# A change to a kernel

A Trainium2 kernel in Tile for eight cores. Each change is traced through the code before it is run; then its result is given, and at the end why.

## The inputs

From the reference program:

~~~python
D_MODEL = 1024
BATCH = 1
SEQ = 512
DEPTH = 2
CHUNK = 64
N_EVEN = (DEPTH + 1) // 2
N_ODD = DEPTH // 2
D_MIX = D_MODEL
D_A = D_MIX // 2
A_HEADS = 8
A_HEAD_DIM = D_A // A_HEADS
A_CONV = 4
LRU_C = 8.0
D_B = D_MIX // 2
B_GROUPS = 8
B_GROUP_DIM = D_B // B_GROUPS
SGU_BLOCK = 128
N_HEADS = 16
HEAD_DIM = D_MODEL // N_HEADS
N_PREV_CHUNKS = 8
BAND = (N_PREV_CHUNKS + 1) * CHUNK
MAX_REL = 256
N_REL = 2 * MAX_REL + 1
D_FF = 2752
FFN_CONV = 3
EPS = 1e-6
NEG_INF = -1e30
kernel_name = "hybrid_rglru_sgu_bandattn_convffn"
~~~

The reference program's inputs, by name, type and shape, before any split over the cores:

~~~text
x: bfloat16 [1, 512, 1024]
norm_ab: bfloat16 [1, 1024]
w_in_ab: bfloat16 [1, 1024, 2048]
lru_conv_w: bfloat16 [1, 4, 512]
lru_conv_b: bfloat16 [1, 512]
lru_gate_r_w: bfloat16 [1, 8, 64, 64]
lru_gate_r_b: bfloat16 [1, 512]
lru_gate_i_w: bfloat16 [1, 8, 64, 64]
lru_gate_i_b: bfloat16 [1, 512]
lru_lambda: bfloat16 [1, 512]
sgu_ln_g: bfloat16 [1, 512]
sgu_ln_b: bfloat16 [1, 512]
sgu_w: bfloat16 [1, 8, 128, 128]
sgu_b: bfloat16 [1, 8, 128]
w_out_ab: bfloat16 [1, 1024, 1024]
norm_attn: bfloat16 [1, 1024]
w_qkv: bfloat16 [1, 1024, 3072]
rel_bias: bfloat16 [1, 16, 513]
w_o: bfloat16 [1, 1024, 1024]
norm_ffn: bfloat16 [2, 1024]
ffn_w_up: bfloat16 [2, 1024, 5504]
ffn_conv_w: bfloat16 [2, 3, 5504]
ffn_conv_b: bfloat16 [2, 5504]
ffn_w_down: bfloat16 [2, 2752, 1024]
norm_final: bfloat16 [1024]
~~~

## The kernel

This version passes the check below. Parts that the changes do not touch are left out, as marked.

~~~python
from concourse import mybir
import concourse.bass as bass
from concourse.masks import make_identity
ALL8 = ("core_a", "core_b", "hbm")
GROUPS = [list(range(8))]
PIECES = [(0, 256), (256, 512)]
T = 512
KT = 8
FF = 344
FFT = [128, 128, 88]
PAD = 4
LRU_C = 8.0
EPS = 1e-6
BF = mybir.dt.bfloat16
F16 = mybir.dt.float16
F32 = mybir.dt.float32
F32R = mybir.dt.float32r
I32 = mybir.dt.int32
AF = mybir.ActivationFunctionType
ALU = mybir.AluOpType
AX = mybir.AxisListType
def input_shard_spec():
# ... lines 23 to 42 left out
class K:
    def __init__(self, tc, ins, outs):
        self.tc = tc
        self.nc = tc.nc
        self.ins = {k: v[:] for k, v in ins.items()}
        self.out = outs[0]
    def rstd(self, out, ms):
        self.nc.gpsimd.tensor_tensor(out, ms, self.powc[:, 0:1].broadcast_to(list(ms.shape)), ALU.pow)
    def row_diag(self, j, rstd):
        nt = (PIECES[j][1] - PIECES[j][0]) // 128
        dg = self.work.tile([128, nt, 128], F32R, tag="dg", name="dg")
        for t in range(nt):
            self.nc.vector.tensor_scalar(dg[:, t, :], self.ident[:], rstd[:, t : t + 1], None, ALU.mult)
        return dg
    def row_bcast(self, rb, j, dg, tag="misc", bufs=2):
        nc = self.nc
        s, e = PIECES[j]
        n = e - s
        psb = self.ps.tile([128, n], F32, tag=tag, bufs=bufs, name="psb")
        for t in range(n // 128):
            nc.tensor.matmul(
                psb[:, t * 128 : (t + 1) * 128], lhsT=self.ones_r[:], rhs=dg[:, t, :], start=True, stop=True
            )
        nc.scalar.copy(rb[:, PAD + s : PAD + e], psb[:])
    def load(self):
        nc, ins = self.nc, self.ins
        W = self.wpool
        dma = nc.sync.dma_start
        x = ins["x"][0]
        self.xin = W.tile([128, 4, 1024], BF, name="xin")
        self.w_in = W.tile([128, KT, 256], BF, name="w_in")
        self.w_in16 = W.tile([128, KT, 256], F16, name="w_in16")
        self.w_out = W.tile([128, KT, 128], BF, name="w_out")
        self.w_o = W.tile([128, KT, 128], BF, name="w_o")
        self.w_qkv = W.tile([128, KT, 3, 128], BF, name="w_qkv")
        self.w_up = [W.tile([128, KT, 2, FF], BF, name=f"w_up{l}") for l in range(2)]
        self.w_dn = [W.tile([128, 3, KT, 128], BF, name=f"w_dn{l}") for l in range(2)]
        self.xs = W.tile([128, 4, 128], BF, name="xs")
        self.prA = W.tile([8, 128], BF, name="prA")
        self.prN = W.tile([8, 128], BF, name="prN")
        self.prB = W.tile([4, 128], BF, name="prB")
        self.prC = W.tile([16, FF], BF, name="prC")
        self.gates = W.tile([65, 2, 64], BF, name="gates")
        self.sguw = W.tile([128, 128], BF, name="sguw")
        self.bsrow = W.tile([1, 128], BF, name="bsrow")
        self.lnb_b = W.tile([128, 64], BF, name="lnb_b")
        self.relraw = W.tile([2, 513], BF, name="relraw")
        self.reltab = W.tile([2, 640], BF, name="reltab")
        self.relr = W.tile([128, 2, 512], BF, name="relr")
        self.relw = W.tile([128, 2, 512], BF, name="relw")
        prA, prB = self.prA, self.prB
        adma = nc.scalar.dma_start
        nc.vector.memset(prA[:], 0.0)
        g = nc.gpsimd.dma_start
        g(out=prA[0:4, 0:64], in_=ins["lru_conv_w"][0])
        g(out=prA[4:5, 0:64], in_=ins["lru_conv_b"])
# ... lines 99 to 119 left out
        wo = ins["w_out_ab"][0]
        dma(out=self.w_out[0:64, :, :], in_=wo[0:512, :].rearrange("(r p) c -> p r c", p=64))
        dma(out=self.w_out[64:128, :, :], in_=wo[512:1024, :].rearrange("(r p) c -> p r c", p=64))
        self.load_up(0, 0)
        dma(out=prB[0:1, :], in_=ins["norm_attn"])
# ... lines 125 to 131 left out
    def load2(self):
        ins = self.ins
        g = self.nc.gpsimd.dma_start
        g(out=self.gates[64:65, 1, :], in_=ins["lru_gate_i_b"])
        g(out=self.sguw[:], in_=ins["sgu_w"][0, 0])
        g(out=self.bsrow[:], in_=ins["sgu_b"][0])
        g(out=self.lnb_b[:], in_=ins["sgu_ln_b"].broadcast_to([128, 64]))
    def load_rel(self):
        nc = self.nc
        nc.gpsimd.tensor_copy(self.reltab[:, 255:639], self.relraw[:, 512:128:-1])
        nc.gpsimd.tensor_copy(self.reltab[:, 0:255], self.relraw[:, 512:513].broadcast_to([2, 255]))
        scr = nc.dram_tensor("rel_scratch", [2, 640], BF)
        nc.sync.dma_start(out=scr[:, 0:639], in_=self.reltab[:, 0:639])
        for h in range(2):
            nc.sync.dma_start(out=self.relr[:, h, :], in_=bass.AP(scr, h * 640, [[1, 128], [1, 512]]))
        self.flip = self.wpool.tile([128, 128], BF, name="flip")
        nc.gpsimd.memset(self.flip[:], 0.0)
        nc.gpsimd.affine_select(
            out=self.flip[:], in_=self.flip[:], compare_op=ALU.not_equal, fill=1.0, base=-127,
            pattern=[[1, 128]], channel_multiplier=1,
        )
    def gated(self, after, **kw):
        d = self.nc.sync.dma_start(**kw)
        if after is not None:
            self.tc.add_manual_dep(
                d.ins, after.ins.name,
                mybir.DependencyInfo(mybir.DependencyClass.Sync, mybir.DependencyReason.DATA),
                reason="keep bulk loads behind the exchange",
            )
        return d
    def load_up(self, l, g, after=None):
        self.gated(
            after,
            out=self.w_up[l][:, :, g, :],
            in_=self.ins["ffn_w_up"][l, :, bass.ds(self.pid * FF + 2752 * g, FF)].rearrange(
                "(t p) c -> p t c", p=128
            ),
        )
    def load_dn(self, l, after=None):
        wd = self.ins["ffn_w_down"][l].rearrange("(r q) c -> q r c", q=FF)
        for t in range(3):
            self.gated(
                after, out=self.w_dn[l][0 : FFT[t], t, :, :], in_=wd[t * 128 : t * 128 + FFT[t], :, :]
            )
    def load_wo(self, after=None):
        ins = self.ins
        self.gated(after, out=self.w_o[:], in_=ins["w_o"][0].rearrange("(r p) c -> p r c", p=128))
    def load_dn0(self, after):
        self.load_dn(0, after)
    def load_attn(self, after=None):
        nc, ins = self.nc, self.ins
        for s in range(3):
            self.gated(
                after,
                out=self.w_qkv[:, :, s, :],
                in_=ins["w_qkv"][0, :, bass.ds(self.pid * 128 + 1024 * s, 128)].rearrange(
                    "(t p) c -> p t c", p=128
                ),
            )
    def prep(self):
        nc = self.nc
        W = self.wpool
        self.ident = W.tile([128, 128], BF, name="ident")
        make_identity(nc, self.ident[:])
        self.zw = W.tile([128, 256], BF, name="zw")
        nc.vector.memset(self.zw[:], 0.0)
    def warm(self, count):
        if count:
            ps = self.ps.tile([128, 256], F32, tag="acc", bufs=2, name="pswarm")
            for _ in range(2 * count):
                self.nc.tensor.matmul(ps[:], lhsT=self.zw[:, 0:128], rhs=self.zw[:], start=True, stop=True)
    def prep_more(self):
        nc = self.nc
        W = self.wpool
        self.ident16 = W.tile([128, 128], F16, name="ident16")
        nc.vector.tensor_copy(self.ident16[:], self.ident[:])
        self.powc = W.tile([128, 1], F32, name="powc")
        nc.vector.memset(self.powc[:, 0:1], -0.5)
        self.tiny = W.tile([64, 1], F32, name="tiny")
        nc.vector.memset(self.tiny[:], 1e-30)
        self.ones = W.tile([1, 64], BF, name="ones")
        nc.vector.memset(self.ones[:], 1.0)
        self.mean1 = W.tile([128, 1], BF, name="mean1")
        nc.vector.memset(self.mean1[:], 1.0 / 1024)
        self.ones_r = W.tile([128, 128], F32R, name="ones_r")
        nc.vector.memset(self.ones_r[:].bitcast(F32), 1.0)
        self.xT = W.tile([128, KT, PAD + T], BF, name="xT")
        nc.vector.memset(self.xT[:, :, 0:PAD], 0.0)
        self.rb = [W.tile([128, PAD + T], F32, name=f"rb{i}") for i in range(2)]
        for b in self.rb:
            nc.vector.memset(b[:, 0:PAD], 0.0)
        self.ac = W.tile([65, T], F16, name="ac")
        nc.vector.memset(self.ac[64:65, :], 1.0)
        for st in range(2):
            nc.vector.memset(self.x_recv[st][0][:, :, 0:1], 0.0)
    def prep2(self):
        nc = self.nc
        W = self.wpool
        pst = self.ps.tile([128, 8], BF, tag="misc", bufs=2, name="pstn")
        nc.tensor.transpose(pst[:], self.prN[:], self.ident[0:8, 0:8])
        self.pn = W.tile([128, 8], F32, name="pn")
        nc.vector.tensor_copy(self.pn[:], pst[:])
    def fold(self, c0, c1):
        self.nc.vector.tensor_tensor(
            self.w_in16[:, :, c0:c1], self.w_in[:, :, c0:c1],
            self.pn[:].unsqueeze(2).broadcast_to([128, KT, c1 - c0]), ALU.mult,
        )
    def prep3(self):
        nc = self.nc
        W = self.wpool
        pst = self.ps.tile([128, 8], BF, tag="acc", bufs=2, name="pst")
        nc.tensor.transpose(pst[:], self.prA[:], self.ident[0:8, 0:8])
        self.pa = W.tile([128, 8], F32, name="pa")
        nc.vector.tensor_copy(self.pa[:], pst[:])
    def prep3_sp(self):
        nc, pa = self.nc, self.pa
        W = self.wpool
        sp = W.tile([64, 8], F32, name="sp")
        lam = pa[0:64, 5:6]
        nc.vector.tensor_scalar(sp[:, 0:1], lam, -1.0, None, ALU.mult)
        nc.vector.tensor_tensor(sp[:, 3:4], lam, sp[:, 0:1], ALU.min)
        nc.vector.tensor_scalar(sp[:, 4:5], sp[:, 0:1], 0.0, None, ALU.max)
        nc.scalar.activation(sp[:, 1:2], sp[:, 3:4], AF.Exp)
        nc.scalar.activation(sp[:, 2:3], sp[:, 1:2], AF.Ln, bias=1.0)
        nc.scalar.preload_act_table_set("gelu_apprx_tanh_and_others")
        self.sp = sp
    def prep3_tail(self):
        nc, sp = self.nc, self.sp
        nc.vector.tensor_tensor(sp[:, 6:7], sp[:, 4:5], sp[:, 2:3], ALU.add)
        nc.vector.tensor_scalar(sp[:, 5:6], sp[:, 6:7], 0.25 * LRU_C, None, ALU.mult)
        nc.vector.tensor_scalar(sp[:, 7:8], sp[:, 6:7], -0.5 * LRU_C, None, ALU.mult)
    def prep4(self):
        nc = self.nc
        W = self.wpool
        psw = self.ps.tile([128, 128], BF, tag="misc", bufs=2, name="psw")
        nc.tensor.transpose(psw[:], self.sguw[:], self.ident[:])
        self.swT = W.tile([128, 128], BF, name="swT")
        nc.vector.tensor_copy(self.swT[:], psw[:])
        nc.vector.memset(self.swT[64:128, 0:64], 0.0)
        psc = self.ps.tile([128, 128], F32, tag="misc", bufs=2, name="psc")
        nc.tensor.matmul(psc[64:128, :], lhsT=self.lnb_b[:], rhs=self.swT[:], start=True, stop=False)
        nc.tensor.matmul(
            psc[64:128, :], lhsT=self.ones[0:1, 0:64], rhs=self.bsrow[:], start=False, stop=True
        )
        self.sguC = W.tile([128, 128], F32, name="sguC")
        nc.vector.tensor_copy(self.sguC[64:128, :], psc[64:128, :])
    def prep_res(self):
        nc = self.nc
        self.xres = self.wpool.tile([128, T], F32, name="xres")
        psx = self.ps.tile([128, T], BF, tag="acc", bufs=2, name="psx")
        for t in range(4):
            nc.tensor.transpose(psx[:, t * 128 : (t + 1) * 128], self.xs[:, t, :], self.ident[:])
        nc.vector.tensor_copy(self.xres[:], psx[:])
        pst = self.ps.tile([128, 52], BF, tag="acc", bufs=2, name="pstb")
        for t in range(3):
            nc.tensor.transpose(
                pst[0 : FFT[t], t * 16 : (t + 1) * 16], self.prC[:, t * 128 : t * 128 + FFT[t]],
                self.ident[0:16, 0:16],
            )
        nc.tensor.transpose(pst[:, 48:52], self.prB[:], self.ident[0:4, 0:4])
        self.pc = self.wpool.tile([128, 52], F32, name="pc")
        nc.vector.tensor_copy(self.pc[:, 0:32], pst[:, 0:32])
        nc.vector.tensor_copy(self.pc[0 : FFT[2], 32:48], pst[0 : FFT[2], 32:48])
        nc.vector.tensor_copy(self.pc[:, 48:52], pst[:, 48:52])
        for r0, r1, c0, c1 in ((0, 128, 1, 32), (0, FFT[2], 33, 48)):
            v = self.pc[r0:r1, c0:c1:2]
            nc.vector.tensor_scalar(v, v, 0.5, None, ALU.mult)
    def prep_bias(self):
        nc = self.nc
        for h in range(2):
            psf = self.ps.tile([128, 512], F32, tag="up", bufs=4, name="psf")
            nc.tensor.matmul(psf[:], lhsT=self.flip[:], rhs=self.relr[:, h, :], start=True, stop=True)
            nc.scalar.activation(self.relw[:, h, :], psf[:], AF.Copy, scale=-1.0)
        nc.gpsimd.memset(self.relw[0:64, :, 448:512], 1e30)
    def first_sq(self, t, eng):
        nc = self.nc
        acc = self.ss0[:, t : t + 1]
        junk = self.work.tile([128, 1024], BF, tag="asb", name="junk")
        if eng == "a":
            nc.scalar.activation(junk[:], self.xin[:, t, :], AF.Square, scale=1.0 / 32, accum_out=acc)
        else:
            nc.vector.tensor_tensor_reduce(
                junk[:], self.xin[:, t, :], self.xin[:, t, :], 1.0 / 1024, 0.0, ALU.mult, ALU.add, acc
            )
    def first_rstd(self, j):
        t0, t1 = PIECES[j][0] // 128, PIECES[j][1] // 128
        ss = self.ss0[:, t0:t1]
        rstd = self.small.tile([128, t1 - t0], F32, tag="fn_r", name="rstd")
        self.nc.vector.tensor_scalar(ss, ss, EPS, None, ALU.add)
        self.rstd(rstd[:], ss)
        return rstd
    def first_T(self, j, tag, bufs):
# ... lines 324 to 329 left out
        for k0 in range(0, KT, kpb):
            pst = self.ps.tile([128, kpb, n], BF, tag=tag, bufs=bufs, name="pstx")
# ... lines 332 to 340 left out
    def mixer_mm(self, j, part):
        nc = self.nc
        s, e = PIECES[j]
        n = e - s
        nt = n // 128
        xT = self.xT
        if part == "v":
            ps = self.ps.tile([128, nt, 64], F32, tag="acc", bufs=2, name="psv")
            for t in range(nt):
                for k in range(KT):
                    nc.tensor.matmul(
                        ps[:, t, :],
                        lhsT=xT[:, k, PAD + s + t * 128 : PAD + s + (t + 1) * 128],
                        rhs=self.w_in16[:, k, 192:256],
                        start=k == 0,
                        stop=k == KT - 1,
                    )
        else:
            c0, c1, halo = (0, 128, 3) if part == "z" else (128, 192, 0)
            ps = self.ps.tile([128, n + halo], F32, tag="up", bufs=4, name="psz")
            for k in range(KT):
                nc.tensor.matmul(
                    ps[0 : c1 - c0, :], lhsT=self.w_in16[:, k, c0:c1], rhs=xT[:, k, PAD + s - halo : PAD + e],
                    start=k == 0, stop=k == KT - 1,
                )
        self.mx[j]["ps" + part] = ps
    def mixer_v(self, j, rstd):
        nc = self.nc
        s, e = PIECES[j]
        n = e - s
        nt = n // 128
        st = self.mx[j]
        W = self.work
        gv = W.tile([128, nt, 64], F32, tag="gv", name="gv")
        for t in range(nt):
            nc.scalar.activation(gv[:, t, :], st["psv"][:, t, :], AF.Gelu_apprx_tanh, scale=rstd[:, t : t + 1])
        st["gv"] = gv
    def mixer_ln(self, j):
        nc = self.nc
        nt = (PIECES[j][1] - PIECES[j][0]) // 128
        gv = self.mx[j]["gv"]
        lnst = self.keep.tile([128, nt, 6], F32, name=f"lnst{j}")
        for t in range(nt):
            nc.vector.bn_stats(lnst[:, t, :], gv[:, t, :])
        self.bcast(self.ln_recv[j][:], lnst[:].rearrange("p t f -> p (t f)"))
    def mixer_z(self, j):
        s, e = PIECES[j]
        z = self.work.tile([128, e - s + 3], F32, tag="mz", name="mz")
        self.nc.vector.tensor_tensor(z[:], self.mx[j]["psz"][:], self.rb[1][:, PAD + s - 3 : PAD + e], ALU.mult)
        self.mx[j]["z"] = z
    def mixer_conv(self, j):
        nc = self.nc
        s, e = PIECES[j]
        n = e - s
        st = self.mx[j]
        W = self.work
        pa, z = self.pa, st["z"]
        c = W.tile([64, n], F32, tag="cva", bufs=1, name="cva")
        nc.vector.tensor_scalar(c[:], z[0:64, 3 : 3 + n], pa[0:64, 3:4], pa[0:64, 4:5], ALU.mult, ALU.add)
        c2 = W.tile([64, n], F32, tag="cvb", bufs=1, name="cvb")
        nc.vector.scalar_tensor_tensor(c2[:], z[0:64, 2 : 2 + n], pa[0:64, 2:3], c[:], ALU.mult, ALU.add)
        c3 = W.tile([64, n], F32, tag="cvc", bufs=1, name="cvc")
        nc.vector.scalar_tensor_tensor(c3[:], z[0:64, 1 : 1 + n], pa[0:64, 1:2], c2[:], ALU.mult, ALU.add)
        self.mixer_ln(j)
        ac = self.ac
        nc.vector.scalar_tensor_tensor(ac[0:64, s:e], z[0:64, 0:n], pa[0:64, 0:1], c3[:], ALU.mult, ALU.add)
    def mixer_psr(self, j):
        s, e = PIECES[j]
        psr = self.ps.tile([64, 2, e - s], F32, tag="misc", bufs=2, name="psr")
        for g in range(2):
            self.nc.tensor.matmul(
                psr[:, g, :], lhsT=self.gates[:, g, :], rhs=self.ac[:, s:e], start=True, stop=True
            )
        self.mx[j]["psr"] = psr
    def mixer_gelu(self, j):
        nc = self.nc
        s, e = PIECES[j]
        n = e - s
        st = self.mx[j]
        W = self.work
        z = st["z"]
        gu = W.tile([128, n], F32, tag="gu", name="gu")
        nc.scalar.activation(gu[64:128, :], z[64:128, 3 : 3 + n], AF.Gelu_apprx_tanh)
        st.update(gu=gu)
    def mixer_gelu_a(self, j):
        nc = self.nc
        s, e = PIECES[j]
        n = e - s
        st = self.mx[j]
        W = self.work
        zg = W.tile([64, n], F32, tag="mzg", name="mzg")
        nc.vector.tensor_tensor(zg[:], st["psg"][0:64, :], self.rb[1][0:64, PAD + s : PAD + e], ALU.mult)
        ga = W.tile([64, n], F32, tag="ga", name="ga")
        nc.scalar.activation(ga[:], zg[:], AF.Gelu_apprx_tanh)
        st.update(ga=ga)
    def mixer_gates_a(self, j):
        nc = self.nc
        s, e = PIECES[j]
        n = e - s
        st = self.mx[j]
        W = self.work
        sp = self.sp
        psr = st["psr"]
        th = W.tile([64, 2, n], F32, tag="th", bufs=1, name="th")
        nc.scalar.activation(th[:], psr[:], AF.Tanh, scale=0.5)
        tt = W.tile([64, n], F32, tag="tt", bufs=1, name="tt")
        nc.scalar.activation(tt[:], th[:, 0, :], AF.Tanh, bias=sp[:, 5:6], scale=sp[:, 5:6])
        st.update(th=th, tt=tt)
    def mixer_gates_b(self, j):
        nc = self.nc
        s, e = PIECES[j]
        n = e - s
        st = self.mx[j]
        W = self.work
        sp = self.sp
        th, tt = st["th"], st["tt"]
        nc.scalar.preload_act_table_set("natural_log_exp_and_others")
        lg = W.tile([64, n], F32, tag="llg", bufs=1, name="llg")
        nc.scalar.activation(lg[:], tt[:], AF.Ln, bias=self.tiny[:], scale=0.25)
        a = W.tile([64, n], F32, tag="la", bufs=1, name="la")
        nc.scalar.activation(a[:], th[:, 0, :], AF.Exp, bias=sp[:, 7:8], scale=sp[:, 7:8])
        sq = W.tile([64, n], F32, tag="lsq", bufs=1, name="lsq")
        nc.scalar.activation(sq[:], lg[:], AF.Exp, scale=0.5)
        st.update(a=a, sq=sq)
    def mixer_ix(self, j):
        nc = self.nc
        s, e = PIECES[j]
        n = e - s
        st = self.mx[j]
        W = self.work
        th = st["th"]
        ix = W.tile([64, n], F32, tag="lix", bufs=1, name="lix")
        nc.vector.scalar_tensor_tensor(ix[:], th[:, 1, :], 1.0, self.ac[0:64, s:e], ALU.add, ALU.mult)
        st["ix"] = ix
    def mixer_scan(self, j):
        nc = self.nc
        s, e = PIECES[j]
        n = e - s
        st = self.mx[j]
        W = self.work
        a, sq, ix = st["a"], st["sq"], st["ix"]
        ia = W.tile([64, n], F32, tag="lia", bufs=1, name="lia")
        nc.vector.scalar_tensor_tensor(ia[:], a[:], 1.0, ix[:], ALU.add, ALU.mult)
        self.mixer_sgu_m(j)
        u = W.tile([64, n], F32, tag="lu", bufs=1, name="lu")
        nc.vector.tensor_tensor(u[:], ia[:], sq[:], ALU.mult)
        h = self.hs
        init = 0.0 if s == 0 else h[:, s - 1 : s]
        nc.vector.tensor_tensor_scan(h[:, s:e], a[:], u[:], init, ALU.mult, ALU.add)
        y = self.ypay[j]
        nc.vector.tensor_tensor(y[0:64, :], h[:, s:e], st["ga"][:], ALU.mult)
        self.bcast(self.y_recv[j][:], y)
    def mixer_sgu(self, j):
        nc = self.nc
        s, e = PIECES[j]
        n = e - s
        nt = n // 128
        W = self.work
        st = self.mx[j]
        mv = self.small.tile([128, nt, 2], F32, tag="mv", name="mv")
        rv = self.ln_recv[j][:].rearrange("p r (t f) -> p r t f", f=6)
        for t in range(nt):
            self.arrived = nc.vector.bn_aggr(mv[:, t, :], rv[:, :, t, :])
        rstd = self.small.tile([128, nt], F32, tag="lnr", name="lnr")
        nc.vector.tensor_scalar(rstd[:], mv[:, :, 1], EPS, None, ALU.add)
        self.rstd(rstd[:], rstd[:])
        st["ln"] = mv, rstd
    def mixer_vn(self, j):
        nc = self.nc
        s, e = PIECES[j]
        nt = (e - s) // 128
        st = self.mx[j]
        mv, rstd = st["ln"]
        vn = self.work.tile([128, nt, 64], F16, tag="vn", name="vn")
        for t in range(nt):
            nc.vector.tensor_scalar(
                vn[:, t, :], st["gv"][:, t, :], mv[:, t, 0:1], rstd[:, t : t + 1], ALU.subtract, ALU.mult
            )
        st["vn"] = vn
    def mixer_sgu_mm(self, j):
        nc = self.nc
        s, e = PIECES[j]
        n = e - s
        nt = n // 128
        W = self.work
        st = self.mx[j]
        vn = st["vn"]
        psm = self.ps.tile([128, n], F32, tag="misc", bufs=2, name="psm")
        for t in range(nt):
            nc.tensor.matmul(
                psm[64:128, t * 128 : (t + 1) * 128], lhsT=vn[:, t, :], rhs=self.swT[:], start=True, stop=True
            )
        st["psm"] = psm
    def mixer_sgu_m(self, j):
# ... lines 535 to 538 left out
        W = self.work
# ... lines 540 to 542 left out
        m = W.tile([128, n], F32, tag="sgm", name="sgm")
# ... lines 544 to 550 left out
        )
        nc.gpsimd.tensor_tensor(y[64:128, :], m[64:128, :], st["gu"][64:128, :], ALU.mult)
    def sem(self):
        self.nsem += 1
        return self.cc.sems[self.nsem - 1]
    def bcast(self, recv, src):
        sem = self.sem()
        self.cc.remote_dma_broadcast_einops(
            recv, src[:], remote_sem=sem, repeat="R p f -> S p R f"
        )
        trig = self.nc.cur_bb.bb.instructions[-1]
        self.cc.wait_inc(sem, 16, acquire=[recv])
        return trig
    def proj_out(self, j, recv, w):
        nc = self.nc
        s, e = PIECES[j]
        ps = self.ps.tile([128, e - s], F32, tag="acc", bufs=2, name="pso")
        for r in range(8):
            nc.tensor.matmul(ps[:], lhsT=w[:, r, :], rhs=recv[:, r, :], start=r == 0, stop=r == 7)
        return ps
    def resid(self, j, ps, stage, gcol):
        nc = self.nc
        s, e = PIECES[j]
        n = e - s
        xr = self.xres[:, s:e]
        nc.vector.tensor_tensor(xr, xr, ps[:], ALU.add)
        g = self.pc[:, gcol : gcol + 1]
        sq = self.work.tile([128, n], BF, tag="sq", name="sq")
        if stage == 0 and j == 0:
            nc.gpsimd.tensor_tensor(sq[:], xr, xr, ALU.mult)
        else:
            nc.scalar.activation(sq[:], xr, AF.Square)
        pay = self.xpay[stage][j]
        if stage < 3:
            nc.vector.tensor_scalar(pay[:, 0 : n // 2].bitcast(BF), xr, g, None, ALU.mult)
            return sq, None
        xg = self.work.tile([128, n], BF, tag="xgf", name="xgf")
        nc.vector.tensor_scalar(xg[:], xr, g, None, ALU.mult)
        return sq, xg
    def send_x(self, j, stage, sqxg):
        nc = self.nc
        sq, xg = sqxg
        s, e = PIECES[j]
        n = e - s
        nt = n // 128
        pay = self.xpay[stage][j]
        pss = self.ps.tile([128, nt], F32, tag="misc", bufs=2, name="pss")
        for t in range(nt):
            nc.tensor.matmul(
                pss[:, t : t + 1], lhsT=sq[:, t * 128 : (t + 1) * 128], rhs=self.mean1[:],
                start=True, stop=True,
            )
        if xg is not None:
            pst = self.ps.tile([128, n], BF, tag="misc", bufs=2, name="pstf")
            for t in range(nt):
                nc.tensor.transpose(
                    pst[:, t * 128 : (t + 1) * 128], xg[:, t * 128 : (t + 1) * 128], self.ident[:]
                )
            nc.scalar.copy(pay[:, 0 : n // 2].bitcast(BF), pst[:])
        nc.vector.tensor_scalar(pay[:, n // 2 : n // 2 + nt], pss[:], EPS / 8, None, ALU.add)
        return self.bcast(self.x_recv[stage][j][:, :, 1:], pay)
    def norm_stats(self, j, stage):
        nc = self.nc
        s, e = PIECES[j]
        n = e - s
        nt = n // 128
        recv = self.x_recv[stage][j]
        ss = self.small.tile([128, nt], F32, tag="nss", name="nss")
        self.arrived = nc.vector.tensor_reduce(
            ss[:], recv[:, :, 1 + n // 2 : 1 + n // 2 + nt].rearrange("p r t -> p t r"), AX.X, ALU.add
        )
        rstd = self.small.tile([128, nt], F32, tag="nrs", name="nrs")
        self.rstd(rstd[:], ss[:])
        return rstd
    def norm_in(self, j, stage):
        recv = self.x_recv[stage][j]
        rstd = self.norm_stats(j, stage)
        if j > 0 and stage != 1:
            m = (PIECES[j - 1][1] - PIECES[j - 1][0]) // 2
            self.nc.vector.tensor_copy(recv[:, :, 0:1], self.x_recv[stage][j - 1][:, :, m : m + 1])
        return rstd
    def ffn_up(self, l, stage, pending, bulk=None):
        nc = self.nc
        rb = self.rb[stage % 2]
        W = self.work
        items = [(j, t, g) for j in range(len(PIECES)) for t in range(3) for g in range(2)]
        st = {}
        trig = {}
        def col(t, g, i):
            m = FFT[t]
            c = t * 16 + ((3 * l + i) * 2 + g if i < 3 else 12 + 2 * l + g)
            return self.pc[0:m, c : c + 1]
        def mm(i):
            j, t, g = items[i]
            n = PIECES[j][1] - PIECES[j][0]
            m = FFT[t]
            ps = self.ps.tile([128, n + 2], F32, tag="up", bufs=4, name="psup")
            for k in range(KT):
                nc.tensor.matmul(
                    ps[0:m, :],
                    lhsT=self.w_up[l][:, k, g, t * 128 : t * 128 + m],
                    rhs=self.x_recv[stage][j][:, k, 0 : 1 + n // 2].bitcast(BF),
                    start=k == 0,
                    stop=k == KT - 1,
                )
            st["ps", i] = ps
        def scale(i):
            j, t, g = items[i]
            s, e = PIECES[j]
            n = e - s
            m = FFT[t]
            ps = st.pop(("ps", i))
            z = W.tile([128, n + 2], F16, tag="fz", bufs=4, name="fz")
            nc.vector.tensor_tensor(z[0:m, :], ps[0:m, :], rb[0:m, PAD + s - 2 : PAD + e], ALU.mult)
            a = W.tile([128, n], F16, tag="fa", name="fa")
            nc.scalar.activation(
                a[0:m, :], z[0:m, 2 : 2 + n], AF.Identity, bias=col(t, g, 3), scale=col(t, g, 2)
            )
            b = W.tile([128, n], F16, tag="fb", bufs=4, name="fb")
            nc.scalar.activation(b[0:m, :], z[0:m, 1 : 1 + n], AF.Copy, scale=col(t, g, 1))
            st["z", i] = (z, a, b, n)
        def tap(i):
            _, t, g = items[i]
            m = FFT[t]
            z, a, b, n = st["z", i]
            c0 = W.tile([128, n], F16, tag="fc0", bufs=3, name="fc0")
            nc.vector.scalar_tensor_tensor(
                c0[0:m, :], z[0:m, 0:n], col(t, g, 0), a[0:m, :], ALU.mult, ALU.add
            )
            st["c0", i] = c0
        def add(i):
            _, t, g = items[i]
            m = FFT[t]
            z, a, b, n = st.pop(("z", i))
            c0 = st.pop(("c0", i))
            c = W.tile([128, n], F16, tag=f"fd{g}", bufs=3, name="fd")
            eng = nc.gpsimd if g == 1 and i < len(items) - 1 else nc.vector
            eng.tensor_tensor(c[0:m, :], c0[0:m, :], b[0:m, :], ALU.add)
            st["c", i] = c
            if g == 0:
                th = W.tile([128, n], F32, tag="fth", name="fth")
                nc.scalar.activation(th[0:m, :], c[0:m, :], AF.Tanh, scale=0.5)
                st["th", i] = th
        def gate(i):
            _, t, g = items[i]
            m = FFT[t]
            th, gt = st.pop(("th", i)), st.pop(("c", i))
            sg = W.tile([128, 256], F16, tag="fsg", name="fsg")
            nc.vector.scalar_tensor_tensor(sg[0:m, :], th[0:m, :], 1.0, gt[0:m, :], ALU.add, ALU.mult)
            st["sg", i] = sg
        def hidden(i):
            j, t, g = items[i]
            m = FFT[t]
            sg, ut = st.pop(("sg", i)), st.pop(("c", i + 1))
            h = self.hpay[l][j][t]
            eng = nc.gpsimd if i < len(items) - 2 else nc.vector
            eng.tensor_tensor(h[:], sg[0:m, :], ut[0:m, :], ALU.mult)
            trig[j, t] = self.bcast(self.h_recv[l][j][t][:], h)
        n = len(items)
        r0 = self.norm_in(0, stage)
        bulk[0](self.arrived)
        r1 = dg = None
        for i in range(n + 2):
            if i < n:
                if i == 6:
                    self.row_bcast(rb, 1, dg)
                if i == 0:
                    pending[0]()
                mm(i)
                if i == 0:
                    self.row_bcast(rb, 0, self.row_diag(0, r0))
                if i == 1:
                    pending[1]()
                scale(i)
                if i == 0:
                    continue
            late = i >= n
            if i - 1 < n:
                tap(i - 1)
            if not late and i % 2 == 1 and i >= 3:
                gate(i - 3)
            if i - 1 < n:
                add(i - 1)
            if not late and i % 2 == 1 and i >= 3:
                hidden(i - 3)
            if late and i == n + 1:
                gate(n - 2)
                hidden(n - 2)
            if i == 2:
                r1 = self.norm_in(1, stage)
                bulk[1](self.arrived)
            if i == 3:
                dg = self.row_diag(1, r1)
        return trig
    def ffn_down(self, j, l, mid=None):
        nc = self.nc
        s, e = PIECES[j]
        n = e - s
        ps = self.ps.tile([128, n], F32, tag="acc", bufs=2, name="psd")
        for t in range(3):
            m = FFT[t]
            recv = self.h_recv[l][j][t]
            for r in range(8):
                nc.tensor.matmul(
                    ps[:], lhsT=self.w_dn[l][0:m, t, r, :], rhs=recv[:, r, :],
                    start=(t == 0 and r == 0), stop=(t == 2 and r == 7),
                )
            if t == 0 and mid is not None:
                mid()
        return ps
    def qk_mm(self, j, stage, mid=None):
        nc = self.nc
        n = PIECES[j][1] - PIECES[j][0]
        xg = self.x_recv[stage][j]
        pq = self.ps.tile([128, 2, n], F32, tag="acc", bufs=2, name="psqk")
        for i in range(2):
            for k in range(KT):
                nc.tensor.matmul(
                    pq[:, i, :], lhsT=self.w_qkv[:, k, i, :], rhs=xg[:, k, 1 : 1 + n // 2].bitcast(BF),
                    start=k == 0, stop=k == KT - 1,
                )
            if i == 0 and mid is not None:
                mid()
        return pq
    def qk_scale(self, j, stage, pq):
        nc = self.nc
        s, e = PIECES[j]
        rb = self.rb[stage % 2][:, PAD + s : PAD + e]
        nc.vector.scalar_tensor_tensor(self.qT[:, s:e], pq[:, 0, :], -0.125, rb, ALU.mult, ALU.mult)
        nc.vector.tensor_tensor(self.kT[:, s:e], pq[:, 1, :], rb, ALU.mult)
    def v_mm(self, j, stage, rstd):
# ... lines 782 to 784 left out
        for t in range(s // 128, e // 128):
            ps = self.ps.tile([128, 128], F32, tag="up", bufs=4, name="psv2")
# ... lines 787 to 793 left out
    def attn_scores(self, qt):
        nc = self.nc
        W = self.work
        w = (qt + 1) * 128
        mx = self.small.tile([128, 6], F32, tag="amx", bufs=4, name="amx")
        p = W.tile([128, 2, w], F16, tag=f"ap{qt}", bufs=1, name="ap")
        for h in range(2):
            hp = slice(h * 64, (h + 1) * 64)
            pss = self.ps.tile([128, w], F32, tag="up", bufs=4, name="pssc")
# ... lines 803 to 806 left out
            sb = W.tile([128, 512], F32, tag="asb", name="asb")
# ... lines 808 to 816 left out
    def attn_norm(self, pm):
        p, mx = pm
        self.nc.vector.reciprocal(mx[:, 4:6], mx[:, 2:4])
        for h in range(2):
            self.nc.vector.tensor_scalar(p[:, h, :], p[:, h, :], mx[:, 4 + h : 5 + h], None, ALU.mult)
    def attn_T(self, qt, pm, mid=None):
        nc = self.nc
        if mid is not None:
            mid()
        p, _ = pm
        w = (qt + 1) * 128
        out = []
        for h in range(2):
            pst = self.ps.tile([128, w], F16, tag="misc", bufs=2, name="pstp")
            for b in range(qt + 1):
                nc.tensor.transpose(
                    pst[:, b * 128 : (b + 1) * 128], p[:, h, b * 128 : (b + 1) * 128], self.ident16[:]
                )
            pt = self.work.tile([128, 512], F16, tag="apt", bufs=4, name="apt")
            if h == 0:
                nc.scalar.copy(pt[:, 0:w], pst[:])
            else:
                nc.vector.tensor_copy(pt[:, 0:w], pst[:])
            out.append(pt)
        return out
    def attn_pv(self, qt, pts):
        nc = self.nc
        pso = self.ps.tile([128, 128], F32, tag="acc", bufs=2, name="psov")
        for h in range(2):
            hp = slice(h * 64, (h + 1) * 64)
            for b in range(qt + 1):
                nc.tensor.matmul(
                    pso[hp, :], lhsT=self.vt[:, b, hp], rhs=pts[h][:, b * 128 : (b + 1) * 128],
                    start=b == 0, stop=b == qt,
                )
        j = next(j for j, (s, e) in enumerate(PIECES) if s <= qt * 128 < e)
        s, e = PIECES[j]
        nc.vector.tensor_copy(self.opay[j][:, qt * 128 - s : (qt + 1) * 128 - s], pso[:])
        if (qt + 1) * 128 == e:
            self.bcast(self.o_recv[j][:], self.opay[j])
    def final(self, j):
# ... lines 858 to 863 left out
        for t in range(nt):
            fo = self.work.tile([128, 8, 128], BF, tag="asb", name="fo")
# ... lines 866 to 871 left out
    def build(self):
        tc, nc = self.tc, self.nc
        NP = len(PIECES)
# ... lines 875 to 882 left out
        ):
            kp = self.keep
            ln = [e - s for s, e in PIECES]
            self.ln_recv = [kp.tile([128, 8, ln[j] // 128 * 6], F32, name=f"lnr{j}") for j in range(NP)]
            self.ypay = [kp.tile([128, ln[j]], F16, name=f"yp{j}") for j in range(NP)]
            self.y_recv = [kp.tile([128, 8, ln[j]], F16, name=f"yr{j}") for j in range(NP)]
            xw = [n // 2 + n // 128 for n in ln]
            self.xpay = [[kp.tile([128, xw[j]], F32, name=f"xp{st}_{j}") for j in range(NP)] for st in range(4)]
            xr = [[kp.tile([128, 8, 1 + xw[j]], F32, name=f"xr{st}_{j}") for j in range(NP)] for st in range(2)]
            self.x_recv = [xr[0], xr[1], xr[0], xr[1]]
            self.hpay = [[[kp.tile([FFT[t], ln[j]], F16, name=f"hp{l}_{j}_{t}") for t in range(3)] for j in range(NP)] for l in range(2)]
            hr = [[kp.tile([FFT[t], 8, ln[j]], F16, name=f"hr{j}_{t}") for t in range(3)] for j in range(NP)]
            self.h_recv = [hr, hr]
            self.opay = [kp.tile([128, ln[j]], F16, name=f"op{j}") for j in range(NP)]
            self.o_recv = self.y_recv
            self.qT = kp.tile([128, T], F16, name="qT")
            self.kT = kp.tile([128, T], F16, name="kT")
            self.vt = kp.tile([128, 4, 128], F16, name="vt")
            self.hs = kp.tile([64, T], F32, name="hs")
            shared = [*self.ln_recv, *self.y_recv]
            shared = [t[:] for t in shared]
            for st in range(2):
                shared += [t[:, :, 1:] for t in self.x_recv[st]]
            for j in range(NP):
                shared += [t[:] for t in hr[j]]
            nsem = (1 + 1 + 4 + 6 + 1) * NP
            with tc.collective(replica_groups=GROUPS, shared_outs=shared, sems=nsem) as self.cc:
                E = mybir.EngineType
                with tc.manual_schedule(engines={E.PE, E.Activation, E.DVE, E.Pool}):
                    self.body()
    def body(self):
        nc = self.nc
        self.ss0 = self.wpool.tile([128, 4], F32, name="ss0")
        nc.scalar.preload_act_table_set("natural_log_exp_and_others")
        self.prep()
        self.load()
        self.prep_more()
        self.warm(6)
        self.prep2()
        TA = self.first_T(0, "misc", 2)
        self.warm(8)
        self.first_sq(0, "a")
        self.first_sq(1, "v")
        nc.scalar.copy(*[v[:] for v in TA[0]])
        nc.vector.tensor_copy(*[v[:] for v in TA[1]])
        r0 = self.first_rstd(0)
        self.load2()
        self.fold(0, 64)
        self.fold(64, 128)
        dg0 = self.row_diag(0, r0)
        self.mixer_mm(0, "z")
        self.row_bcast(self.rb[1], 0, dg0)
        self.fold(192, 256)
        self.prep3()
        self.mixer_z(0)
        self.first_sq(2, "a")
        self.prep3_sp()
        self.fold(128, 192)
        self.mixer_mm(0, "v")
        self.mixer_v(0, r0)
        self.mixer_mm(0, "g")
        self.mixer_gelu(0)
        self.mixer_conv(0)
        self.prep3_tail()
        self.mixer_gelu_a(0)
        self.mixer_psr(0)
        self.mixer_gates_a(0)
        TB = self.first_T(1, "up", 4)
        self.first_sq(3, "v")
        self.mixer_ix(0)
        r1 = self.first_rstd(1)
        self.prep4()
        self.mixer_gates_b(0)
        nc.scalar.copy(*[v[:] for v in TB[1]])
        self.mixer_sgu(0)
        self.load_up(0, 1, self.arrived)
        dg1 = self.row_diag(1, r1)
        nc.vector.tensor_copy(*[v[:] for v in TB[0]])
        self.mixer_vn(0)
        self.row_bcast(self.rb[1], 1, dg1)
        self.mixer_sgu_mm(0)
        self.mixer_mm(1, "z")
        self.mixer_scan(0)
        nc.scalar.preload_act_table_set("gelu_apprx_tanh_and_others")
        self.mixer_mm(1, "v")
        self.mixer_z(1)
        self.mixer_v(1, r1)
        self.mixer_mm(1, "g")
        self.mixer_gelu(1)
        self.mixer_conv(1)
        self.mixer_gelu_a(1)
        self.mixer_psr(1)
        self.mixer_gates_a(1)
        self.load_rel()
        self.prep_res()
        self.mixer_ix(1)
        ps = self.proj_out(0, self.y_recv[0], self.w_out)
        sx = self.resid(0, ps, 0, 49)
        self.mixer_gates_b(1)
        nc.scalar.preload_act_table_set("exp_and_others")
        self.mixer_sgu(1)
        self.mixer_vn(1)
        self.mixer_sgu_mm(1)
        self.send_x(0, 0, sx)
        self.mixer_scan(1)
        self.prep_bias()
        sx = self.ffn(0, 0, 48, self.late_proj(self.y_recv[1], self.w_out, 0, 49), (self.load_dn0, self.load_attn))
        self.attn_all(sx)
        sx = self.ffn(1, 2, 51, self.late_proj(self.o_recv[1], self.w_o, 2, 50), (lambda a: None, lambda a: self.load_dn(1, a)))
        sx()
        for j in range(2):
            self.final(j)
    def late_proj(self, recv, w, stage, gcol):
        box = []
        def project():
            ps = self.proj_out(1, recv, w)
            box.append(self.resid(1, ps, stage, gcol))
        return project, lambda: self.send_x(1, stage, box[0])
    def attn_all(self, send_prev):
        rb = self.rb[1]
        dg0 = self.row_diag(0, self.nr0)
        def mid():
            self.row_bcast(rb, 0, dg0)
            send_prev()
        pq = self.qk_mm(0, 1, mid)
        self.qk_scale(0, 1, pq)
        self.v_mm(0, 1, self.nr0)
        r1 = self.norm_in(1, 1)
        self.load_wo(self.arrived)
        self.load_up(1, 0, self.arrived)
        self.load_up(1, 1, self.arrived)
        p0 = self.attn_scores(0)
        dg1 = self.row_diag(1, r1)
        p1 = self.attn_scores(1)
        self.attn_norm(p0)
        pq = self.qk_mm(1, 1)
        self.row_bcast(rb, 1, dg1, "up", 4)
        t0 = self.attn_T(0, p0, lambda: self.attn_norm(p1))
        t1 = self.attn_T(1, p1)
        self.attn_pv(0, t0)
        self.attn_pv(1, t1)
        self.qk_scale(1, 1, pq)
        self.v_mm(1, 1, r1)
        p2 = self.attn_scores(2)
        p3 = self.attn_scores(3)
        ps = self.proj_out(0, self.o_recv[0], self.w_o)
        self.attn_norm(p2)
        sx = self.resid(0, ps, 2, 50)
        t2 = self.attn_T(2, p2)
        self.attn_norm(p3)
        self.send_x(0, 2, sx)
        self.attn_pv(2, t2)
        t3 = self.attn_T(3, p3)
        self.attn_pv(3, t3)
    def ffn(self, l, stage, gcol, pending, bulk=None):
        self.ffn_up(l, stage, pending, bulk)
        ps0 = self.ffn_down(0, l)
        sx = self.resid(0, ps0, stage + 1, gcol)
        ps1 = self.ffn_down(1, l, lambda: self.send_x(0, stage + 1, sx))
        if stage + 1 < 3:
            self.nr0 = self.norm_in(0, stage + 1)
        sx1 = self.resid(1, ps1, stage + 1, gcol)
        return lambda: self.send_x(1, stage + 1, sx1)
def kernel(tc, ins, outs):
    K(tc, ins, outs).build()
~~~

## The check

Each version is built for the chip and then run in the instruction-level simulator with its race detector on. The run must end, and the outputs must be finite and agree with the reference within bounds. A version can fail by a data race, a semaphore race, a deadlock, NaN or inf, wrong values, a read of memory that it has not written, or a refusal by the build. The simulator fills memory that was never written with NaN and refuses most reads of bytes that still belong to an earlier tile. Tile gives a tile its slot at its first write; tiles of one tag take their slots in the order in which the code first writes them, while other ready work may be reordered; a deadlock over slots is found when the kernel is built.

## Change 1, to the kernel above

~~~diff
--- before.py
+++ after.py
@@ -231,8 +231,8 @@
         nc.tensor.transpose(pst[:], self.prN[:], self.ident[0:8, 0:8])
         self.pn = W.tile([128, 8], F32, name="pn")
         nc.vector.tensor_copy(self.pn[:], pst[:])
-    def fold(self, c0, c1):
-        self.nc.vector.tensor_tensor(
+    def fold(self, c0, c1, eng=None):
+        (eng or self.nc.vector).tensor_tensor(
             self.w_in16[:, :, c0:c1], self.w_in[:, :, c0:c1],
             self.pn[:].unsqueeze(2).broadcast_to([128, KT, c1 - c0]), ALU.mult,
         )
@@ -281,7 +281,9 @@
         psx = self.ps.tile([128, T], BF, tag="acc", bufs=2, name="psx")
         for t in range(4):
             nc.tensor.transpose(psx[:, t * 128 : (t + 1) * 128], self.xs[:, t, :], self.ident[:])
-        nc.vector.tensor_copy(self.xres[:], psx[:])
+        nc.scalar.copy(self.xres[:], psx[:])
+    def prep_pc(self):
+        nc = self.nc
         pst = self.ps.tile([128, 52], BF, tag="acc", bufs=2, name="pstb")
         for t in range(3):
             nc.tensor.transpose(
@@ -401,9 +403,9 @@
         nc.vector.scalar_tensor_tensor(c2[:], z[0:64, 2 : 2 + n], pa[0:64, 2:3], c[:], ALU.mult, ALU.add)
         c3 = W.tile([64, n], F32, tag="cvc", bufs=1, name="cvc")
         nc.vector.scalar_tensor_tensor(c3[:], z[0:64, 1 : 1 + n], pa[0:64, 1:2], c2[:], ALU.mult, ALU.add)
-        self.mixer_ln(j)
         ac = self.ac
         nc.vector.scalar_tensor_tensor(ac[0:64, s:e], z[0:64, 0:n], pa[0:64, 0:1], c3[:], ALU.mult, ALU.add)
+        self.mixer_ln(j)
     def mixer_psr(self, j):
         s, e = PIECES[j]
         psr = self.ps.tile([64, 2, e - s], F32, tag="misc", bufs=2, name="psr")
@@ -629,7 +631,7 @@
             m = (PIECES[j - 1][1] - PIECES[j - 1][0]) // 2
             self.nc.vector.tensor_copy(recv[:, :, 0:1], self.x_recv[stage][j - 1][:, :, m : m + 1])
         return rstd
-    def ffn_up(self, l, stage, pending, bulk=None):
+    def ffn_up(self, l, stage, pending, bulk, late):
         nc = self.nc
         rb = self.rb[stage % 2]
         W = self.work
@@ -714,32 +716,32 @@
             if i < n:
                 if i == 6:
                     self.row_bcast(rb, 1, dg)
-                if i == 0:
+                if i == late:
                     pending[0]()
                 mm(i)
                 if i == 0:
                     self.row_bcast(rb, 0, self.row_diag(0, r0))
-                if i == 1:
+                if i == late + 1:
                     pending[1]()
                 scale(i)
                 if i == 0:
                     continue
-            late = i >= n
+            tail = i >= n
             if i - 1 < n:
                 tap(i - 1)
-            if not late and i % 2 == 1 and i >= 3:
+            if not tail and i % 2 == 1 and i >= 3:
                 gate(i - 3)
             if i - 1 < n:
                 add(i - 1)
-            if not late and i % 2 == 1 and i >= 3:
+            if not tail and i % 2 == 1 and i >= 3:
                 hidden(i - 3)
-            if late and i == n + 1:
+            if tail and i == n + 1:
                 gate(n - 2)
                 hidden(n - 2)
-            if i == 2:
+            if i == 2 + late // 2:
                 r1 = self.norm_in(1, stage)
                 bulk[1](self.arrived)
-            if i == 3:
+            if i == 3 + late // 2:
                 dg = self.row_diag(1, r1)
         return trig
     def ffn_down(self, j, l, mid=None):
@@ -926,8 +928,9 @@
         nc.scalar.copy(*[v[:] for v in TA[0]])
         nc.vector.tensor_copy(*[v[:] for v in TA[1]])
         r0 = self.first_rstd(0)
+        self.fold(0, 64)
+        self.fold(128, 192, nc.gpsimd)
         self.load2()
-        self.fold(0, 64)
         self.fold(64, 128)
         dg0 = self.row_diag(0, r0)
         self.mixer_mm(0, "z")
@@ -937,7 +940,6 @@
         self.mixer_z(0)
         self.first_sq(2, "a")
         self.prep3_sp()
-        self.fold(128, 192)
         self.mixer_mm(0, "v")
         self.mixer_v(0, r0)
         self.mixer_mm(0, "g")
@@ -953,11 +955,13 @@
         r1 = self.first_rstd(1)
         self.prep4()
         self.mixer_gates_b(0)
+        self.warm(6)
         nc.scalar.copy(*[v[:] for v in TB[1]])
         self.mixer_sgu(0)
         self.load_up(0, 1, self.arrived)
         dg1 = self.row_diag(1, r1)
         nc.vector.tensor_copy(*[v[:] for v in TB[0]])
+        self.load_rel()
         self.mixer_vn(0)
         self.row_bcast(self.rb[1], 1, dg1)
         self.mixer_sgu_mm(0)
@@ -965,28 +969,31 @@
         self.mixer_scan(0)
         nc.scalar.preload_act_table_set("gelu_apprx_tanh_and_others")
         self.mixer_mm(1, "v")
+        self.prep_res()
+        self.prep_pc()
         self.mixer_z(1)
         self.mixer_v(1, r1)
         self.mixer_mm(1, "g")
         self.mixer_gelu(1)
         self.mixer_conv(1)
         self.mixer_gelu_a(1)
+        ps = self.proj_out(0, self.y_recv[0], self.w_out)
         self.mixer_psr(1)
+        sx = self.resid(0, ps, 0, 49)
         self.mixer_gates_a(1)
-        self.load_rel()
-        self.prep_res()
+        self.warm(6)
         self.mixer_ix(1)
-        ps = self.proj_out(0, self.y_recv[0], self.w_out)
-        sx = self.resid(0, ps, 0, 49)
         self.mixer_gates_b(1)
         nc.scalar.preload_act_table_set("exp_and_others")
+        self.send_x(0, 0, sx)
+        self.warm(4)
         self.mixer_sgu(1)
         self.mixer_vn(1)
         self.mixer_sgu_mm(1)
-        self.send_x(0, 0, sx)
+        self.warm(6)
         self.mixer_scan(1)
         self.prep_bias()
-        sx = self.ffn(0, 0, 48, self.late_proj(self.y_recv[1], self.w_out, 0, 49), (self.load_dn0, self.load_attn))
+        sx = self.ffn(0, 0, 48, self.late_proj(self.y_recv[1], self.w_out, 0, 49), (self.load_dn0, self.load_attn), 3)
         self.attn_all(sx)
         sx = self.ffn(1, 2, 51, self.late_proj(self.o_recv[1], self.w_o, 2, 50), (lambda a: None, lambda a: self.load_dn(1, a)))
         sx()
@@ -1034,8 +1041,8 @@
         self.attn_pv(2, t2)
         t3 = self.attn_T(3, p3)
         self.attn_pv(3, t3)
-    def ffn(self, l, stage, gcol, pending, bulk=None):
-        self.ffn_up(l, stage, pending, bulk)
+    def ffn(self, l, stage, gcol, pending, bulk, late=0):
+        self.ffn_up(l, stage, pending, bulk, late)
         ps0 = self.ffn_down(0, l)
         sx = self.resid(0, ps0, stage + 1, gcol)
         ps1 = self.ffn_down(1, l, lambda: self.send_x(0, stage + 1, sx))
~~~

### Trace

1. Hunks in order.
 - `fold` gains `eng`; it touches `w_in`, `pn`, `w_in16`.
 - `prep_res`: the `xres` copy moves from `nc.vector` to `nc.scalar`; the rest becomes `prep_pc` (`pstb`, tag "acc", and `pc`).
 - `mixer_conv`: `mixer_ln(j)` moves after the write of `ac`.
 - `ffn_up` gains `late`. `pending[0]` runs at `i == late`, `pending[1]` at `i == late + 1`, `norm_in(1)` at `i == 2 + late // 2`, `row_diag(1)` at `i == 3 + late // 2`. The local `late` becomes `tail`.
 - `body`: the fold of 128..192 goes to gpsimd and earlier; warms are added ("acc"); `load_rel`, `prep_res`, `prep_pc`, `proj_out(0)`, `resid(0)` and `send_x(0, 0)` move up; the first `ffn` call passes 3.
 - `ffn` forwards `late=0` by default.

2. Fold on Pool. Are the operands legal? `w_in16`, `w_in` and `pn` are all SBUF tiles, and GpSimd is barred from PSUM. `pn` is written in `prep2` by `nc.vector.tensor_copy(self.pn[:], pst[:])`, before the call. The columns 128..192 are first read by `mixer_mm(0, "g")`, later in the code. The columns of the four folds, 0..64, 64..128, 128..192 and 192..256, still cover the tile once each. Tile orders the cross-engine read after the write.

3. `xres` on ScalarE. `psx` is [128, 512] BF in PSUM, 1 KiB per partition, one bank; ScalarE may read PSUM at any dtype, and the output is SBUF. `prep_pc` follows directly, so `pc` exists before `resid(0, ps, 0, 49)` reads column 49. `xs`, `prB` and `prC` are loads; some of their DMA lines are left out.

4. "acc" has two slots. First writes now run `psv` (piece 1, from `mixer_mm(1, "v")`), `psx`, `pstb`. Could `pstb` deadlock, since `psv` is read only by `mixer_v(1, r1)`, which is written after `prep_pc`? PE stops at the first `pstb` transpose until `psx` is released. ACT's list at that point is the table preload, the `xres` copy (its `psx` transposes precede the stop on PE), then the two Gelus of `mixer_v`. Those need `psv`, finished earlier on PE, and `r1`, from `first_rstd(1)`, earlier still on DVE and Pool. If `gv` reuses a slot, its last reader is `mixer_vn(0)`, earlier on DVE. ACT therefore reaches the Gelus without PE or the blocked DVE copies of `pc`. No cycle.

5. Before that, `warm(6)` after `mixer_gates_b(0)` takes an "acc" slot with no reader; earlier holders `pst` and `psv(0)` have readers earlier in the code. `proj_out(0)` next takes "acc" after `psv` or `pstb`, both read by instructions already ahead on ACT and DVE. The later warms follow `pso`, which `resid(0)` reads with `nc.vector.tensor_tensor(xr, xr, ps[:], ALU.add)` before the next warms. These counts close.

6. "misc" has two slots. Order is now `psr(1)`, `pss`, `psm(1)`. `psr(1)` is read by `mixer_gates_a(1)` before `send_x(0, 0, sx)`; `pss` is read inside `send_x` by the DVE add of `EPS / 8`. `psm(1)` thus replaces `psr(1)`. Its own reader is in `mixer_sgu_m`, partly left out. No cycle appears in printed lines.

7. `mixer_ln` moved. It reads `gv`, made by `mixer_v`; its exchange is traced before `mixer_sgu(j)` reads `ln_recv[j]`. `ac` is consumed by `mixer_psr` later. `load_rel` moved earlier still precedes `prep_bias`, the reader of `flip` and `relr`. `proj_out(0)` reads `y_recv[0]`, whose `bcast` and `wait_inc` stand in `mixer_scan(0)`, earlier. Semaphores are handed out by `self.nsem += 1`, one per exchange, and the number of exchanges is unchanged.

8. `ffn_up` in the first call: `late` = 3, stage 0, n = 12 items, so i runs 0..13. By hand:
 - i = 0: `norm_in(0, 0)` has run ahead of the loop; `mm(0)`, the row broadcast, `scale(0)`.
 - i = 1, 2: `mm`, `scale`, `tap`, `add`; no pending call, no `norm_in(1)`.
 - i = 3: `pending[0]()` does `proj_out(1, y_recv[1])` and `resid(1, ...)`; then `mm(3)`, `gate(0)`, `hidden(0)`; then `i == 2 + late // 2` is 2 + 1 = 3, so `r1 = self.norm_in(1, stage)`.
 - i = 4: `pending[1]()` is `send_x(1, 0, box[0])`; then `row_diag(1, r1)`.
 - i = 6: `row_bcast(rb, 1, dg)`; `mm(6)` reads piece 1.
 - i = 12, 13: `tail` true, the final gate and hidden.
 Is the send of piece 1 ahead of its read? In the unchanged kernel send was at i = 1 and `norm_in(1)` at i = 2. Now the read is at i = 3 and the send at i = 4.

9. Who writes `x_recv[0][1]` before i = 3? `norm_stats` reads `recv[:, :, 1 + n // 2 : 1 + n // 2 + nt]`, n = 256, nt = 2, so columns 129..130 of all eight ranks. The only fill is `self.bcast(self.x_recv[stage][j][:, :, 1:], pay)` in `send_x(1, 0, ...)`, first issued at i = 4. `prep_more` clears only `self.x_recv[st][0][:, :, 0:1]`, piece 0 and column 0. `send_x(0, 0, sx)` fills piece 0. Stage 2 shares the tile but runs later. So nothing has written those columns in the code before the reduction.

10. Could the later `wait_inc(sem, 16, acquire=[recv])` still hold the reduction? It is traced after the reduction, inside `manual_schedule` with DVE in its list, so its acquire applies to accesses that follow. DVE also has the `pss` add of `send_x` after the reduction, and that add makes the payload to be sent; delaying the reduction until the exchange would contradict DVE order. A local dependency therefore orders the read before the receive, not after it. The same holds on all eight cores, since every core runs this code. Peers' writes might also meet the read, but whether the collective's readiness signals exclude that is not printed; the unwritten read does not depend on it.

11. Consequence: the sum `ss` is taken from bytes filled with NaN, then `r1` by pow, then `rb[0]` for piece 1. The second `ffn` call uses `late=0`, send at 1 and read at 2, so it is sound. The rename to `tail` removes the reassignment of the parameter, so `i == late` keeps its meaning.

12. Weighing: the only fault found is the early `norm_in(1, 0)`, certain on every schedule. NaN would spread from it, but the read of unwritten receive columns comes first. The forecast is a read of memory never written; NaN as the reported symptom is the nearest alternative, a race with the remote writes the next.

Verdict before the run: it reads memory that it has not written, or goes out of bounds (chance of passing: 3 in 100).

### Result

The version read memory that it had not written, or went out of bounds.

~~~text
concourse.bass_interp.WorkerFailure: Worker process crashed during simulation: 1 (exit code 1), 6 (exit code 1), 7 (exit code 1), 8 (exit code 1)
Worker 1 raised RuntimeError: Attempt to read data for sbuf tensor xr0_1_124 (id: 21) accessed memory that's uninitialized
(The other workers' errors are in this exception's `raised`, and on stderr.)
~~~

## Trying a fix

Steps 8 to 10 found this: Worker 1's `xr0_1_124` is `x_recv[0][1]`, read by `norm_in(1, 0)` at i = 3, before the send at i = 4. The added `2 + late // 2` rounds 3 down; rounding up supplies the order and keeps `late` at 3.

~~~diff
--- before.py
+++ after.py
@@ -739,8 +739,8 @@
                 gate(n - 2)
                 hidden(n - 2)
-            if i == 2 + late // 2:
+            if i == 2 + (late + 1) // 2:
                 r1 = self.norm_in(1, stage)
                 bulk[1](self.arrived)
-            if i == 3 + late // 2:
+            if i == 3 + (late + 1) // 2:
                 dg = self.row_diag(1, r1)
         return trig
~~~

With `late` = 3 the send runs early in i = 4, `norm_in(1)` late in i = 4, `row_diag` at 5 and `row_bcast` at 6, so `dg` is ready. With 0 the order stays 2 and 3. DVE holds the payload's add and the taps, and Pool the send, before the reduction, so no cycle appears. The remaining risk is a race or wrong value that the early stop hid; the slot counts closed, so passing is likely. Chance of passing: 87 in 100.

The patched version passed the check.

The run confirms that the two rounded-up trips pass the check; the patched version was not run on a chip. It cures the fault: send and reduction now both fall in i = 4, in that order. The new trip of `row_diag` was not tested apart from that of `norm_in(1)`. The reduction and `load_attn` move one trip later than the change had them. The formula still fails from `late` = 4, where the read is at 4 and the send at 5.

## Why change 1 failed

The deciding rule is a settled fact of the collective interface: `wait_inc` by default executes nothing, and its `acquire=` makes only this core's later accesses wait. The unchanged kernel was protected because it sent at i = 1 and read at i = 2.

A chip would be harmed: VectorE is a strict FIFO by the Trainium skill, and the reduction stands ahead of the `EPS / 8` add, so it would take leftover bytes as statistics (not run).

The trace in hindsight. Steps 8 to 10 decided it, and they hold. Whether `gv` reuses a slot, in step 4, rests on the default count of the `work` pool, which stands in lines left out; the step's conclusion holds either way, since `mixer_vn(0)` is earlier on DVE.

The message settles the ranking in step 12: the unwritten read stops the run before NaN can spread.

The slot orders of steps 4 to 6 stand unchanged in the patched version, which builds and runs. Step 6 left the reader of `psm` in the partly omitted `mixer_sgu_m` open, and step 10 left the peers' writes open; neither carried the forecast.

To carry over. When a parameter delays a send and its matching read by different formulas, tabulate both trip numbers for each value passed, and where they are equal the order within the trip: a `wait_inc` with `acquire=` protects only this core's accesses traced after it.
